# A change to a kernel

A Trainium2 kernel in raw Bass. Each change is traced through the code before it is run; then its result is given, and at the end why.

## The inputs

From the reference program:

~~~python
D_MODEL = 1024
BATCH = 1
SEQ = 512
DEPTH = 2
N_A_LAYERS = DEPTH // 2
N_B_LAYERS = DEPTH - N_A_LAYERS
D_FF = ((8 * D_MODEL // 3 + 255) // 256) * 256
N_FFN_PER_LAYER = 2
POOL_WINDOWS = (2, 4, 8, 16)
POOL_GROUPS = len(POOL_WINDOWS)
POOL_GROUP_DIM = D_MODEL // POOL_GROUPS
ATTN_GROUPS = ((128, 1), (512, 4), (2048, 16))
N_ATTN_GROUPS = len(ATTN_GROUPS)
HEAD_DIM = 64
HEADS_PER_GROUP = D_MODEL // (2 * HEAD_DIM)
QKV_WIDTH = N_ATTN_GROUPS * HEADS_PER_GROUP * HEAD_DIM
O_WIDTH = HEADS_PER_GROUP * HEAD_DIM
ROPE_THETA = 10000.0
N_NORMS_PER_LAYER = 6
RMS_EPS = 1e-6
NEG_BIG = -1e30
CTX_LEN = 256
GRID_W = 64
N_MIXERS = 4
GROUP_W = D_MODEL // N_MIXERS
D_MIX = GROUP_W * N_MIXERS
HG_DK = 64
HG_DV = 64
HG_HEADS = GROUP_W // HG_DV
HG_CHUNK = 64
GA_HEADS = GROUP_W // HEAD_DIM
GA_KV = GA_HEADS // 2
DF_V = 64
DF_QK = DF_V // 2
DF_HEADS = GROUP_W // DF_V
WN_HEADS = GROUP_W // HEAD_DIM
WN_KV = WN_HEADS // 2
WINDOW = 128
Q_BLOCK = 128
LN_EPS = 1e-5
def setup_inputs(seed=0):
    out = dict(first_inputs(seed))
    for name, value in second_inputs(seed + 1).items():
        if name != "x":
            out[name + "_2"] = value
    return out
def setup_inputs(seed=0):
    import zlib
    import numpy as np
    out = dict(_drawn_inputs(seed))
    spreads = {}
    factors = {'ctx_2': 8.0,
     'c_ctx_2': 4.564,
     'b_ada_2': 7.286,
     'hg_lb_logits_2': 8.0,
     'hg_norm_g_2': 8.0,
     'ga_q_norm_g_2': 8.0,
     'ga_k_norm_g_2': 8.0,
     'df_lambda_2': 8.0,
     'df_subln_g_2': 8.0,
     'wn_sink_2': 8.0}
    for name, (base, spread) in spreads.items():
        noise = np.random.default_rng([zlib.crc32(name.encode()), seed]).standard_normal(out[name].shape)
        drawn = base * np.exp(spread * noise) if base else spread * noise
        out[name] = __import__('jax').numpy.asarray(drawn.astype(out[name].dtype))
    for name, factor in factors.items():
        out[name] = (out[name] * factor).astype(out[name].dtype)
    return out
~~~

## The kernel

This version passes the check below. Parts that the changes do not touch are left out, as marked.

~~~python
import math
from contextlib import ExitStack, nullcontext
import numpy as np
import concourse.bass as bass
from concourse import mybir
from concourse.alu_op_type import AluOpType as ALU
F32 = mybir.dt.float32
F32R = mybir.dt.float32r
BF16 = mybir.dt.bfloat16
I32 = mybir.dt.int32
ACT = mybir.ActivationFunctionType
AX = mybir.AxisListType
P = 128
D = 1024
KC = D // P
# ... lines 16 to 36 left out
FOUR = 4 * P
# ... lines 38 to 62 left out
def constants():
# ... lines 64 to 69 left out
    for d in range(P):
        first = (d // 32) % 2 == 0
        m[d + 32 if first else d - 32, d] = -1.0 if first else 1.0
# ... lines 73 to 77 left out
    for h in (16, 8):
# ... lines 79 to 83 left out
        first = ((p // h) % 2 == 0)[:, None]
        c[f"cos{h}"], c[f"sin{h}"] = np.cos(ang), np.where(first, -1.0, 1.0) * np.sin(ang)
# ... lines 86 to 100 left out
        (s >> (l + 1) == tt >> (l + 1)) & ((s >> l) % 2 == 0) & ((tt >> l) % 2 == 1) for l in range(NLOW - 1)]
    back = [s == tt] + [
        (s >> (l + 1) == tt >> (l + 1)) & ((s >> l) % 2 == 1) & ((tt >> l) % 2 == 0) for l in range(NLOW - 1)]
    levels = np.stack([np.stack(low, 1), np.stack(back, 1)], 1).reshape(P, -1).astype(np.float32)
# ... lines 105 to 113 stand in the diff
V_AT = (0, 0, 1, 0, 1, 1)
def tile_plan():
    plan = []
    def ffn(layer, i):
        f0 = 0
        for part in FF_PARTS:
            for j in range(part):
                plan.append(("cols", "ffn_w_gate", (layer, i), (f0 + j) * P))
                plan.append(("cols", "ffn_w_up", (layer, i), (f0 + j) * P))
            for m in range(KC):
                plan.append(("down", (layer, i), f0, part, m))
                if (layer, i) in ADA_FFNS and part != FF_PARTS[-1]:
                    n = sum(t[0] == "ada" for t in plan)
                    plan.append(("ada", n // 4, n % 4))
            f0 += part
    def pool():
        plan.extend(("cols", "pool_w_in", (0,), m * P) for m in range(KC))
        plan.extend(("group", g) for g in (0, 2))
        plan.extend(("cols", "pool_w_out", (0,), m * P) for m in range(KC))
    def attention():
        for hp in range(A_HEADS // 2):
            for g in range(3):
                plan.append(("cols", "attn_w_q", (0,), (g * 4 + hp) * P))
                plan.append(("cols", "w_k", (), (g * 4 + hp) * P))
                plan.append(("cols", "w_v", (), (g * 4 + hp) * P))
        plan.extend(("attn_o", m) for m in range(0, KC, 2))
    def mixers(layer):
        w = lambda c: plan.append(("cols", "w_in_2", (layer,), c * P))
        heads = lambda base, hp: plan.append(("heads", layer, base * P, hp))
# ... lines 143 to 145 left out
        for what, a in ATTEND_TILES:
            kind, hp = ATTENDS[a]
            if kind == "diff":
                w(dict(q=12, k=14, v=16, g=26)[what] + hp)
            elif what in "kv":
                w(dict(k=10, v=11)[what] + (10 if kind == "window" else 0))
            else:
                heads((8 if kind == "global" else 18) if what == "q" else (24 if kind == "global" else 28), hp)
        plan.extend(("mix_o", layer, m) for m in range(KC))
# ... lines 155 to 160 left out
    for layer in range(DEPTH):
# ... lines 162 to 165 left out
LOADED = [n for n, ada in enumerate(IS_ADA) if not ada]
NS = len(LOADED)
def even_runs(first, blocks):
    at = lambda b: [LOADED[first + 4 * b + j] for j in range(4)]
    b = 0
    while b < blocks:
        e, step = b + 1, None
        while e < blocks:
            d = {y - x for x, y in zip(at(e - 1), at(e))}
            if d not in ({4}, {8}) or (step is not None and d != {step}):
                break
            step = min(d)
            e += 1
        yield b, e - b, step or 4
# ... lines 180 to 182 left out
def lay_out_tiles(a):
    out = np.zeros((NT, P, KC, P), np.float32)
    for n, t in enumerate(tile_plan()):
        if t[0] == "cols":
            w = a[t[1]][t[2]][:, t[3]:t[3] + P]
        elif t[0] == "down":
            w = a["ffn_w_down"][t[1]][t[2] * P:(t[2] + t[3]) * P, t[4] * P:(t[4] + 1) * P]
        elif t[0] == "ada":
            layer, at = divmod(t[1] * FOUR, 3 * D)
            w = a["w_ada_2"][layer][t[2] * 2 * P:(t[2] + 1) * 2 * P, at:at + FOUR].reshape(2, P, 4, P).transpose(0, 2, 1, 3)
        elif t[0] == "heads":
            w = a["w_in_2"][t[1]][:, t[2]:t[2] + 2 * P].reshape(D, 4, HEAD)[:, [t[3], t[3] + 2]].reshape(D, P)
        elif t[0] == "mix_o":
            w = a["w_out_2"][t[1]][:, t[2] * P:(t[2] + 1) * P].reshape(4, 4, HEAD, P)
            w = np.stack([w[0], w[1][[0, 2, 1, 3]], w[2], w[3][[0, 2, 1, 3]]])
        elif t[0] == "group":
# ... lines 199 to 217 left out
def dilated_units():
    units = []
    for i in range(LQ):
        for h in range(2):
# ... lines 222 to 224 left out
            units.append((i, h, blocks))
    return units
def score_units(a, layer):
    kind, units = ATTENDS[a][0], []
    nq = NQ if layer < DEPTH - 1 else LQ
    heads = 2 if kind == "diff" else 1
    count = 2 * heads
    def unit(tiles, masks, h, of_ctx):
        if kind == "diff":
            lanes = [(HEAD * h + HEAD // 2 * m, HEAD // 2) for m in range(2)]
        else:
            lanes = [(HEAD * h_, HEAD) for h_ in range(2)]
        i = tiles[0][0]
        at = (i if not of_ctx or i >= LQ else nq + i) * count
        units.append(dict(tiles=tiles, masks=masks, lanes=lanes, n=tiles[0][3], h=2 * h, at=at, of_ctx=of_ctx, below=(nq + i) * count))
    for i in range(0, nq, 2):
        for h in range(heads):
            unit([(i + t, t * CTX, SEQ, CTX) for t in range(2)], [], h, True)
        for t in range(i, min(i + 2, LQ)):
            lo, hi = (max(t - 1, 0), min(t + 2, LQ)) if kind == "window" else (0, LQ)
            masks = [((j - lo) * P, "wprev" if j < t else "wnext") for j in range(lo, hi) if j != t and kind == "window"]
            for h in range(heads):
                unit([(t, 0, lo * P, (hi - lo) * P)], masks, h, False)
    return units
def value_groups(a, layer):
    kind, groups = ATTENDS[a][0], []
    for j in (LQ, LQ + 1):
        groups.append(dict(j=j, q0=0, n=SEQ, masks=[]))
    for j in range(LQ):
        lo, hi = (max(j - 1, 0), min(j + 2, LQ)) if kind == "window" else (0, LQ)
        masks = [((i - lo) * P, "wnext" if i > j else "wprev") for i in range(lo, hi) if i != j and kind == "window"]
        groups.append(dict(j=j, q0=lo * P, n=(hi - lo) * P, masks=masks))
    if layer < DEPTH - 1:
        for j in (LQ, LQ + 1):
            groups.append(dict(j=j, q0=SEQ, n=CTX, masks=[]))
    w = HEAD // 2 if kind == "diff" else HEAD
    out = [dict(g, m=m, lanes=[(HEAD * h + at, w, h) for h in range(2)]) for g in groups for m, at in enumerate(range(0, HEAD, w))]
    for i, g in enumerate(out):
        mine = [k for k, o in enumerate(out) if (o["q0"] == SEQ) == (g["q0"] == SEQ)]
# ... lines 264 to 340 stand in the diff
        self.n = {}
    def take(self, name, k=1):
        at = self.n.get(name, 0)
        self.n[name] = at + k
        return at
    def at(self, name):
        return self.n.get(name, 0)
# ... lines 348 to 352 left out
def build(nc, wts, par, con, tab, masks, levels, pos, x, ctx_in, out, scratch, stop=None):
    ctx = ExitStack()
    with ctx:
# ... lines 356 to 385 left out
        def mask(name):
            return mk[:, MASKS.index(name) * P:(MASKS.index(name) + 1) * P]
# ... lines 388 to 414 left out
        taken = sem("taken")
# ... lines 416 to 436 left out
        fv_ready, v_ready, aux_full, aux_done = sem("fv_ready"), sem("v_ready"), sem("aux_full"), sem("aux_done")
# ... lines 438 to 451 left out
        for layer in range(DEPTH):
            PHASES += [("ada", layer), ("scan", layer, 0), ("scan", layer, 1), ("attend", layer), ("mix", layer)]
        PHASES = PHASES[:stop]
        H_TOTAL = KC * (1 + sum(p[0] in ("ffn", "pool", "dilated", "mix") for p in PHASES))
# ... lines 456 to 464 left out
        LAST = len(ATTENDS) - 1
# ... lines 466 to 469 left out
        def fill_bank(fill):
            return 2 if fill in PROLOGUE and PROLOGUE.index(fill) % 2 else 4
        def lanes_of(a):
            return 4 if ATTENDS[a][0] == "diff" else 2
        def of_unit(v, a, u, at=None):
# ... lines 475 to 543 left out
        def halves(v, l):
# ... lines 545 to 558 left out
        def x_parts(layer=None):
# ... lines 560 to 594 left out
        def _(pool):
# ... lines 596 to 630 left out
            def low_parts(parts, ready):
                for src, hi, lo in parts:
                    pool.wait_ge(part_hi, c.take("part") + 1)
# ... lines 634 to 647 left out
        def _(act):
# ... lines 649 to 672 left out
            def loop_tiles(n0, blocks, after):
                for b, times, step in even_runs(n0 + 2, blocks):
                    with turns(act, times) as i:
                        for j in range(4):
# ... lines 677 to 679 left out
                            act.wait_ge(raw_in[at % RAW], i * (16 * step // RAW) + 16 * (at // RAW + 1))
# ... lines 681 to 700 left out
            def high_parts(parts):
                for src, hi, lo in parts:
                    act.wait_ge(part_ready, c.take("part") + 1)
                    act.activation(hi, src, ACT.Copy).then_inc(part_hi, 1)
            def h_squares():
                base = c.at("h")
# ... lines 707 to 711 left out
            def ffn(layer, i):
                h_squares()
                for part in FF_PARTS:
                    def silu(i, n, j):
                        if j % 2 == 0:
                            act.wait_ge(taken, i * 4 + (n + 1))
# ... lines 718 to 720 left out
                    if part != FF_PARTS[-1]:
                        tiles_loop(KC)
                exp_ln_tables()
                for m in range(KC):
                    tile()
                    if m:
                        act.wait_ge(taken, c.at("tile") - 1 + 4)
                        square(fo[:, m - 1, :])
                act.wait_ge(taken, c.at("tile") + 4)
# ... lines 730 to 743 left out
            def attend_dilated(scale):
                units = attention()
                q, k, v, p, pt, o = buffers()
                u0, g0 = c.at("unit"), c.at("group")
                ends = []
                for u in units:
                    ends.append(g0 + len(groups(u)) + (ends[-1] - g0 if ends else 0))
                def evacuate(i):
                    for b, blocks in enumerate(groups(units[i])):
# ... lines 753 to 760 left out
                for i, u in enumerate(units):
                    n = len(u["blocks"]) * P
                    act.wait_ge(neg_ready, u0 + i + 1)
                    if i >= len(p):
                        act.wait_ge(pt_full, ends[i - len(p)])
# ... lines 766 to 769 left out
                evacuate(len(units) - 1)
                c.take("unit", len(units))
            def dilated():
# ... lines 773 to 789 left out
                norm(taken, lambda k: n - 4 + k // 2 + 1 + 4, lambda k: fo[:, k, :])
# ... lines 791 to 802 left out
            def decays(s, t, way, layer):
# ... lines 804 to 808 left out
                last = t * P + (P - 1 if way == 0 else 0)
                act.activation(qi[s % 3], b, ACT.Exp)
                ins = act.activation(kd[s % 2], b, ACT.Exp, scale=-1.0, bias=sz[:, last:last + 1])
# ... lines 812 to 824 left out
            def scan(layer, hp):
                for j, what in enumerate("qgfif"):
                    n = tile()
                    if what in "qg":
                        v = (sq_q if what == "q" else sg)[:, 0:tokens(what, layer)]
                        act.wait_ge(taken, n + 1 + 4)
# ... lines 831 to 834 left out
                for way in range(2):
# ... lines 836 to 841 left out
                    for i in range(-1, NQ):
                        if i + 1 < NQ:
                            decays(s0 + i + 1, tiles_[i + 1], way, layer)
                        if i >= 0 and has_output(tiles_[i], layer):
# ... lines 846 to 849 left out
                            for rows, cols, l in far_products(way):
                                ins = act.activation(far[n % 2][rows, :, cols], ps[rows, 6:8, cols.start:cols.stop], ACT.Copy)
# ... lines 852 to 858 left out
            def head_rstd_of(fill, n_tok):
                act.wait_ge(aux_full, c.take("aux") + 1)
                b = banks(fill_bank(fill), n_tok)
                own(act.activation(b, b, ACT.Ln, bias=eps_c, scale=1.0 / HEAD))
                act.activation(b, b, ACT.Exp, scale=-0.5).then_inc(head_rstd, 1)
            def gate_silu(n_tok):
                act.wait_ge(gate_in, c.take("gate") + 1)
# ... lines 866 to 873 stand in the diff
                    n_tok = tokens(what, layer)
                    if what == "g":
                        gate_silu(n_tok)
                    elif ATTENDS[a][0] == "global" and what in "kq":
                        head_square(a, what, n_tok)
                def finish(fill):
                    what, a = fill
                    if what == "v":
                        c.take("aux")
                    elif ATTENDS[a][0] == "global" and what in "kq":
                        head_rstd_of(fill, tokens(what, layer))
                def exps(a, i):
                    u, scale = score_units(a, layer)[i], scale_of(ATTENDS[a][0])
                    act.wait_ge(negm_ready, c.take("scores") + 1)
                    m, d = of_unit(negm, a, u), of_unit(den2, a, u)
                    for t, (_, col_, _, n) in enumerate(u["tiles"]):
# ... lines 890 to 893 left out
                def rows(a):
                    n_i, n_l = out_tiles(layer), lanes_of(a)
                    act.wait_ge(scores_done, c.at("scores"))
                    if ATTENDS[a][0] == "window":
                        sunk = slice(LQ * n_l, (n_i + LQ) * n_l)
                        act.activation(esink[:, sunk], esink[:, sunk], ACT.Exp)
                    act.wait_ge(shrink_in, c.take("rows") + 1)
                    act.activation(shrink[:, 0:LQ * n_l], shrink[:, 0:LQ * n_l], ACT.Exp).then_inc(shrunk, 1)
                    act.wait_ge(den_given, c.at("rows"))
# ... lines 903 to 905 left out
                def weights(a, i):
                    g, scale = value_groups(a, layer)[i], scale_of(ATTENDS[a][0])
# ... lines 908 to 914 left out
                def end(a):
                    if ATTENDS[a][0] != "diff":
                        return
                    n_q = out_tiles(layer) * P
                    act.wait_ge(v_used, c.at("item"))
                    act.activation(osq[:, 0:n_q], banks(0, n_q), ACT.Square).then_inc(osq_ready, 1)
                    act.wait_ge(orms_full, c.take("orms") + 1)
# ... lines 922 to 928 stand in the diff
            def mix(layer):
                for m in range(KC):
                    tile()
                for k in range(KC):
# ... lines 933 to 951 left out
            run = dict(ffn=ffn, pool=pool, keep=keep, dilated=dilated, ada=ada_phase, scan=scan, attend=attend_phase, mix=mix)
# ... lines 953 to 955 left out
        def _(pe):
# ... lines 957 to 963 left out
            def mm3(outs, s, k, hi, lo, cols, start, stop):
                for w, x_, first, last in ((wh, hi, start, False), (wh, lo, False, False), (wl, hi, False, stop)):
                    for out_, at in zip(outs, cols):
                        ins = pe.matmul(out_, w[:, s, k * P:(k + 1) * P], x_(k, at), start=first, stop=last)
                return ins
            def settle():
                if c.at("tile"):
                    pe.wait_ge(taken, c.at("tile") + 4)
            def tiles_loop(n0, times, kn, hi, lo):
                with pe.Fori(0, times) as i:
                    for j in range(4):
                        pe.wait_ge(lo_done, i * 4 + (n0 + j + 1))
                        pe.wait_ge(taken, i * 4 + (n0 + j + 1))
# ... lines 977 to 979 left out
            def chunks(k, kn, hi, lo):
                tiles_loop(c.take("tile", k // 4 * 4), k // 4, kn, hi, lo)
                for j in range(k % 4):
                    n = tile()
                    pe.wait_ge(taken, n + 1)
# ... lines 985 to 991 left out
            def pair():
                n = tile()
                pe.wait_ge(taken, n + 3)
                return n, [2 * (n % 2), 2 * (n % 2) + 1]
            def down_and_ada(part):
                n0, g0 = c.take("tile", KC), c.take("ada group", KC // 4)
                with pe.Fori(0, KC // 4) as i:
                    for j in range(4):
                        n, at = n0 + j, LOADED[n0 + j] + 1
                        pe.wait_ge(lo_done, i * 4 + (n + 1))
                        pe.wait_ge(taken, i * 4 + (n + 1))
                        for k in range(part):
                            ins = mm3([ps[:, n % 4, 0:SEQ]], n % SPLIT, k, a_hi, a_lo, [0], k == 0, k == part - 1)
# ... lines 1005 to 1034 left out
            def first_two(tiles):
                n0, x0 = c.take("tile", 2), c.take("x", KC)
                pe.wait_ge(lo_done, n0 + 2)
                for k in range(KC):
                    pe.wait_ge(x_ready, x0 + k + 1)
                    for j, (bb, rr) in enumerate(tiles):
# ... lines 1041 to 1049 left out
            def ffn(layer, i):
# ... lines 1051 to 1053 left out
                for number, part in enumerate(FF_PARTS):
                    chunks(2 * part - (2 if number == 0 else 0), KC, x_hi, x_lo)
                    wait_a(part)
                    if part != FF_PARTS[-1]:
                        if has_ada(layer, i):
                            down_and_ada(part)
                        else:
                            chunks(KC, part, a_hi, a_lo)
                for m in range(KC):
                    n = tile()
                    pe.wait_ge(taken, n + 1)
                    for k in range(part):
                        ins = mm3([ps[:, n % 4, :]], n % SPLIT, k, a_hi, a_lo, [0], k == 0, k == part - 1)
# ... lines 1067 to 1092 left out
            def settle_but_this(n):
                pe.wait_ge(taken, n + 4)
            def attend_dilated():
                units = attention()
# ... lines 1097 to 1099 left out
                def scores(i):
                    u = units[i]
                    if i >= 2:
                        pe.wait_ge(p_ready, u0 + i - 1)
                    if i >= 1 and over(u) and over(units[i - 1]):
                        pe.wait_ge(p_ready, u0 + i)
                    for b, n in key_runs(i, u):
                        g, j, _ = u["blocks"][b]
                        masked = [a for a in range(b, b + n) if u["blocks"][a][2] is not None]
                        out_ = slot(i, u)[:, b * P:(b + n) * P]
                        ins = pe.matmul(out_, q(u, g), k(u, g, j, n), start=True, stop=not masked, skip_group_check=True)
                        for a in masked:
                            ins = pe.matmul(slot(i, u)[:, a * P:(a + 1) * P], mask("ident"), mask(u["blocks"][a][2]),
                                            start=False, stop=a == masked[-1], skip_group_check=True)
                    ins.then_inc(s_full, 1)
                def transposes(i):
                    u = units[i]
                    pe.wait_ge(p_ready, u0 + i + 1)
                    for b, blocks in enumerate(groups(u)):
# ... lines 1119 to 1124 left out
                        evacuated.append((name, c.at(name)))
                        for a, blk in enumerate(blocks):
                            ins = pe.transpose(ps[:, g % 2, a * P:(a + 1) * P], p[i % len(p)][:, blk * P:(blk + 1) * P], ident)
                        ins.then_inc(pt_full, 1)
                def values(i, last_group):
                    u = units[i]
# ... lines 1131 to 1135 left out
                    for b, (g, j, m) in enumerate(u["blocks"]):
                        ins = pe.matmul(o_psum, pt[i % 2][:, b * P:(b + 1) * P], v(u, g, j), start=b == 0, stop=b == n - 1)
                    ins.then_inc(o_full, 1)
                scores(0)
                ends = []
                for i in range(len(units)):
                    if i + 1 < len(units):
                        scores(i + 1)
                    transposes(i)
                    ends.append(len(evacuated))
                    if i >= 1:
                        values(i - 1, ends[i - 1])
                values(len(units) - 1, ends[-1])
                c.take("unit", len(units))
# ... lines 1150 to 1159 left out
            def dilated():
# ... lines 1161 to 1164 left out
                for hp in range(A_HEADS // 2):
                    settle()
                    for g in range(3):
                        for what in range(3):
                            n = tile()
                            pe.wait_ge(taken, n + 1)
# ... lines 1171 to 1176 left out
                            if what:
                                pe.wait_ge(taken, n + 4)
# ... lines 1179 to 1186 left out
                for m in range(0, KC, 2):
                    n, bb = pair()
                    for b in range(2):
                        for k in range(4):
                            blk = b * 4 + k
                            for w, x_, first, last in ((wh, ah, k == 0, False), (wh, al, False, False), (wl, ah, False, k == 3)):
                                ins = pe.matmul(ps[:, bb[b], :], w[:, n % SPLIT, blk * P:(blk + 1) * P],
                                                x_[:, (KC + k) * SEQ:(KC + k + 1) * SEQ], start=first, stop=last)
# ... lines 1195 to 1205 left out
            def products(s, t, way, full):
                pe.wait_ge(ops_ready, s + 1)
                if full:
# ... lines 1209 to 1223 left out
                    for h in range(2):
                        r = slice(HEAD * h, HEAD * (h + 1))
                        for rows, cols, l in far_products(way):
                            ins = pe.matmul(ps[rows, 6 + h, cols], level(s, l)[r, rows], level(s, l)[r, cols], start=True, stop=True)
# ... lines 1228 to 1231 left out
            def step(s, t, full):
# ... lines 1233 to 1245 left out
            def scan(layer, hp):
                if hp == 0:
                    settle()
                    n = c.at("tile")
                    first_two([([2 * ((n + j) % 2), 2 * ((n + j) % 2) + 1], runs(tokens(what, layer))) for j, what in enumerate("qg")])
                for j, what in enumerate("qgfif"):
# ... lines 1252 to 1256 left out
                for way in range(2):
# ... lines 1258 to 1260 left out
                    for i in range(-1, NQ):
                        if i + 1 < NQ:
                            products(s0 + i + 1, tiles_[i + 1], way, has_output(tiles_[i + 1], layer))
                        if i >= 0:
                            step(s0 + i, tiles_[i], has_output(tiles_[i], layer))
                get(d2p, "d2p")
                turn_outputs(so, out_tiles(layer), 6)
            def add_mask(lanes, name, last):
                for out_ in lanes:
# ... lines 1270 to 1284 stand in the diff
                    what, a = fill
                    at = fill_bank(fill) * 512
                    if what == "v":
                        pe.wait_ge(fv_ready, c.take("fv") + 1)
                        for i in range(NQ):
                            ins = pe.transpose(flat[:, at + i * P:at + (i + 1) * P], fv2[:, i * P:(i + 1) * P], ident)
                        c.take("aux")
                        ins.then_inc(aux_full, 1)
                    elif ATTENDS[a][0] == "global" and what in "kq":
# ... lines 1294 to 1296 left out
                        c.take("aux")
                        ins.then_inc(aux_full, 1)
                def scores(a, i):
                    (qh, ql), (kh, kl) = parts_of(Q_AT[a]), parts_of(K_AT[a])
                    u = score_units(a, layer)[i]
                    if i == 0:
                        c.take("parts", len(FIRST_TILES[a]))
                        pe.wait_ge(parts_ready, c.at("parts"))
                        pe.wait_ge(lrow_ready, c.at("rows"))
                        pe.wait_ge(o_free, c.at("ended"))
                        if a == 0:
                            pe.wait_ge(exp_done, c.at("item"))
                    pe.wait_ge(scores_done, c.take("scores"))
                    for q_tile, col_, tok, n in u["tiles"]:
                        for number, (x_, y_) in enumerate(((qh, kh), (qh, kl), (ql, kh))):
                            for lane, (r0, w) in enumerate(u["lanes"]):
                                ins = pe.matmul(ps[:, 6 + lane, col_:col_ + n], x_[r0:r0 + w, q_tile * P:(q_tile + 1) * P], y_[r0:r0 + w, tok:tok + n],
                                                start=number == 0 and col_ == 0, stop=number == 2 and not u["masks"], skip_group_check=True)
                    for number, (col_, name) in enumerate(u["masks"]):
                        ins = add_mask([ps[:, 6 + lane, col_:col_ + P] for lane in range(2)], name, number == len(u["masks"]) - 1)
                    ins.then_inc(scores_full, 1)
                def rows(a):
                    pe.wait_ge(lcol_ready, c.take("rows") + 1)
                    for i in range(out_tiles(layer)):
                        ins = pe.transpose(flat[:, 6 * 512 + i * P:6 * 512 + (i + 1) * P], lcol[:, i * P:(i + 1) * P], ident)
                    ins.then_inc(lt_full, 1)
                def weights(a, i):
                    (qh, ql), (kh, kl) = parts_of(Q_AT[a]), parts_of(K_AT[a])
                    g = value_groups(a, layer)[i]
                    if i == 0:
                        pe.wait_ge(lrow_ready, c.at("rows"))
                        c.take("v", sum(w == "v" for w, of in ATTEND_TILES if of == a))
                        pe.wait_ge(v_ready, c.at("v"))
                        pe.wait_ge(taken, c.at("attend base") + len(PROLOGUE) - 1 + 4)
                        pe.wait_ge(aux_done, c.at("aux"))
                        pe.wait_ge(exp_done, c.at("item"))
                    c.take("item", 2)
                    if i >= rounds(a):
                        pe.wait_ge(exp_done, c.at("item") - 2 * rounds(a))
                    outs = [ps[:, weight_bank(a, i, lane), 0:g["n"]] for lane in range(2)]
                    q = slice(g["q0"], g["q0"] + g["n"])
                    key = slice(g["j"] * P, (g["j"] + 1) * P)
                    for number, (x_, y_) in enumerate(((kh, qh), (kl, qh), (kh, ql), (None, None))):
                        for lane, (r0, w, h) in enumerate(g["lanes"]):
                            r = slice(r0, r0 + w)
                            stat, mov = (ones_r[r, :], lrow[r, q]) if x_ is None else (x_[r, key], y_[r, q])
                            ins = pe.matmul(outs[lane], stat, mov, start=number == 0, stop=number == 3 and not g["masks"], skip_group_check=True)
                            if number == 3 and not g["masks"]:
                                ins.then_inc(st_full, 1)
                    for number, (at_, name) in enumerate(g["masks"]):
                        ins = add_mask([o_[:, at_:at_ + P] for o_ in outs], name, number == len(g["masks"]) - 1)
                    if g["masks"]:
                        ins.then_inc(st_full, 2)
                def values(a, i):
                    g = value_groups(a, layer)[i]
                    if i == 0:
                        pe.wait_ge(o_free, c.at("ended"))
                    for lane, (r0, w, h) in enumerate(g["lanes"]):
                        t = c.take("value")
                        pe.wait_ge(exp_done, t + 1)
                        vv = (nlv if g["m"] else v2)[V_AT[a]][:, g["j"] * P + HEAD * h:g["j"] * P + HEAD * (h + 1)]
                        pe.matmul(flat[HEAD * h:HEAD * (h + 1), g["q0"]:g["q0"] + g["n"]], vv, pring[t % len(pring)][:, 0:g["n"]],
                                  start=g["first"], stop=g["last"], skip_group_check=True).then_inc(v_used, 1)
                def end(a):
                    c.take("ended")
                    if ATTENDS[a][0] == "diff":
                        pe.wait_ge(osq_ready, c.take("osq") + 1)
                        pe.wait_ge(lrow_ready, c.at("rows"))
                        for b, (at_, w) in enumerate(runs(out_tiles(layer) * P)):
# ... lines 1366 to 1372 stand in the diff
            def mix(layer):
                wait_a(KC)
                settle()
                n_tok = out_tiles(layer) * P
# ... lines 1377 to 1380 left out
                for k in range(KC):
                    get(d2p, "d2p")
                    for b, (at, w) in enumerate(runs(n_tok)):
                        ins = pe.matmul(ps[:, 4 + b, 0:w], ones, hc[:, k, at:at + w], start=k == 0, stop=k == KC - 1)
                give(ins, p2d, "p2d")
                for k in range(KC):
                    get(a2p, "a2p")
                    for b, (at, w) in enumerate(runs(n_tok)):
# ... lines 1389 to 1392 left out
            run = dict(ffn=ffn, pool=pool, keep=lambda: None, dilated=dilated, ada=lambda layer: None, scan=scan, attend=attend_phase, mix=mix)
# ... lines 1394 to 1396 left out
        def _(dve):
# ... lines 1398 to 1416 left out
            def took(ins, n):
                ins.then_inc(taken, 1)
                dve.wait_ge(taken, n + 5)
# ... lines 1420 to 1426 left out
            def to_parts(parts, ready, name, form):
                x0 = c.take(name, KC)
                for k, (t, hi, lo) in enumerate(parts):
# ... lines 1430 to 1445 left out
            def down_loop(first, with_ada=False):
                n0 = c.take("tile", KC)
                with dve.Fori(0, KC // 4) as i:
                    for j in range(4):
# ... lines 1450 to 1453 left out
                        if first:
                            dve.tensor_copy(dst, src).then_inc(taken, 1)
                        else:
                            dve.tensor_tensor(dst, dst, src, ALU.add).then_inc(taken, 1)
                    if with_ada:
                        g = c.at("ada group")
                        rows = ada_rows[:, bass.ds(i * FOUR + g % 4 * FOUR, FOUR)]
                        dve.wait_ge(ada_done, i * 4 + 4 * (g + 1))
                        dve.tensor_copy(rows, ps[0:2, 6, :]).then_inc(ada_taken, 1)
                if with_ada:
                    c.take("ada group", KC // 4)
                dve.wait_ge(taken, n0 + KC + 4)
            def ffn_phase(layer, i):
                x_from_h(norm_gain(layer, 4 * i))
                for number, part in enumerate(FF_PARTS):
                    n0 = c.take("tile", 2 * part)
                    s0, o0, a0 = c.take("sil", part), c.take("own", part), c.take("a", part)
                    with dve.Fori(0, part // 2) as it:
                        for j in range(2):
# ... lines 1473 to 1476 left out
                            dve.tensor_tensor(tt[:, j, :], sil[:, j, :], ps[:, (n0 + 2 * j + 1) % 4, :], ALU.mult).then_inc(taken, 2)
                            dve.wait_ge(taken, it * 4 + (n0 + 2 * j + 6))
# ... lines 1479 to 1481 left out
                    dve.wait_ge(a_ready, a0 + part)
                    if number < len(FF_PARTS) - 1:
                        down_loop(number == 0, has_ada(layer, i))
# ... lines 1485 to 1495 left out
            def pool():
                x_from_h(norm_gain(0, 2))
                own(dve.memset(pads[:, :, 0:PAD], 0.0))
                for m in range(KC):
# ... lines 1500 to 1502 left out
                    step, src = 1, 0
                    while step < w:
                        dst = 1 if src != 1 else 2
                        own(dve.tensor_tensor(pads[:, dst, PAD:], pads[:, src, PAD:], pads[:, src, PAD - step:PAD + SEQ - step], ALU.add))
                        src, step = dst, 2 * step
# ... lines 1508 to 1548 left out
            def attend_dilated(scale):
                units = attention()
# ... lines 1551 to 1588 left out
            def dilated():
# ... lines 1590 to 1593 left out
                for hp in range(A_HEADS // 2):
                    for g in range(3):
                        for what in range(3):
# ... lines 1597 to 1602 left out
                            if what:
                                get(p2d, "p2d")
                                last = qk1[:, 2 * g + what - 1, :]
# ... lines 1606 to 1617 left out
            def ada_phase(layer):
# ... lines 1619 to 1626 left out
                if layer == 0:
# ... lines 1628 to 1634 left out
                    for l in range(DEPTH):
                        for a in range(2):
                            one = col("dfl", (l * 4 + 2 * a) * 32, 32)
# ... lines 1638 to 1652 left out
            def finish(layer, gates, gain, chunk):
# ... lines 1654 to 1672 left out
            def operands(s, t, way, full):
                dve.wait_ge(decay_ready, s + 1)
                b = slice(t * P, (t + 1) * P)
                last = P - 1 if way == 0 else 0
                own(dve.tensor_copy(sd[:, s % 4:s % 4 + 1], qi[s % 3][:, last:last + 1]))
                if full:
                    dve.tensor_tensor(qi[s % 3], qi[s % 3], sq_q[:, b], ALU.mult)
                    for l in range(LEVELS):
                        w = halves(level(s, l), l)
                        k_, q_ = halves(sk[:, b], l)[way], halves(sq_q[:, b], l)[1 - way]
# ... lines 1683 to 1744 left out
            def scan(layer, hp):
                for j, (what, dst) in enumerate(zip("qgfif", (sq_q, sg, sz, so, sz2))):
# ... lines 1747 to 1772 left out
                finish(layer, sg, col("hgn", layer), hp)
            def fill_take(a, layer, what):
                kind, n_tok = ATTENDS[a][0], tokens(what, layer)
# ... lines 1776 to 1780 left out
                elif what == "g":
                    took(dve.tensor_copy(sg2[:, 0:n_tok], src), n)
                    dve.sem_inc(gate_in, 1)
                elif kind == "global":
# ... lines 1785 to 1794 left out
            def fill_end(a, layer, what):
                kind, n_tok = ATTENDS[a][0], tokens(what, layer)
                if what == "g":
                    return
                if what == "v":
                    dve.wait_ge(aux_full, c.take("aux") + 1)
                    v = v2[V_AT[a]]
                    own(dve.tensor_copy(v, banks(fill_bank((what, a)), TOK)))
                    dve.sem_inc(aux_done, 1)
                    if kind == "diff":
                        own(dve.tensor_scalar(nlv[V_AT[a]], v, lamc[:, layer:layer + 1], None, ALU.mult))
                    dve.sem_inc(v_ready, 1)
# ... lines 1807 to 1809 left out
                if kind == "global":
                    c.take("aux")
# ... lines 1812 to 1814 left out
                    dve.sem_inc(aux_done, 1)
# ... lines 1816 to 1820 left out
                own(dve.tensor_tensor(tbuf, tbuf, tb[:, z + SEQ:z + 2 * SEQ], ALU.mult))
                own(dve.tensor_tensor(ta, ta, tbuf, ALU.add))
                own(dve.tensor_copy(hi[:, 0:SEQ], ta))
                c.take("parts")
# ... lines 1825 to 1832 stand in the diff
                def scores(a, i):
                    kind, hp = ATTENDS[a]
                    u, scale = score_units(a, layer)[i], scale_of(kind)
                    dve.wait_ge(scores_full, c.take("scores") + 1)
                    n_t = len(u["tiles"])
                    both = ps[:, 6:8, 0:n_t * u["n"]].rearrange("p a (t n) -> p a t n", t=n_t)
                    m = of_unit(negm, a, u)
                    own(dve.tensor_reduce(m, both, AX.X, ALU.max))
                    if not u["of_ctx"]:
                        dve.wait_ge(negm_ready, c.at("scores") - 1)
                        ins = dve.scalar_tensor_tensor(m, m, -scale, of_unit(negm, a, u, u["below"]), ALU.mult, ALU.min)
                    elif kind == "window":
                        sinks = pr[:, PAR_AT["sink"] + layer * 4 + hp:PAR_AT["sink"] + layer * 4 + hp + 3:2]
                        sinks = sinks.unsqueeze(2).to_broadcast([P, 2, n_t])
                        own(dve.scalar_tensor_tensor(m, m, scale, sinks, ALU.mult, ALU.max))
                        own(dve.tensor_tensor(of_unit(esink, a, u), sinks, m, ALU.subtract))
                        ins = dve.tensor_scalar(m, m, -1.0, None, ALU.mult)
                    else:
                        ins = dve.tensor_scalar(m, m, -scale, None, ALU.mult)
                    ins.then_inc(negm_ready, 1)
                def rows(a):
                    kind, scale = ATTENDS[a][0], scale_of(ATTENDS[a][0])
                    n_i, n_l = out_tiles(layer), lanes_of(a)
                    near_, ctx_ = slice(0, LQ * n_l), slice(n_i * n_l, (n_i + LQ) * n_l)
                    dve.wait_ge(negm_ready, c.at("scores"))
# ... lines 1858 to 1860 left out
                    dve.wait_ge(shrunk, c.take("rows") + 1)
# ... lines 1862 to 1866 left out
                    dve.wait_ge(lnd_ready, c.at("rows"))
# ... lines 1868 to 1873 left out
                    of = lambda v: v.rearrange("p (i a) -> p i a", a=n_l)
                    dve.tensor_copy(to[:, :, :, 0], of(hcol[:, 0:cols].bitcast(F32)))
                    dve.tensor_tensor(to[:, :, :, 1], of(nr), of(hcol[:, 0:cols].bitcast(F32)), ALU.subtract).then_inc(lcol_ready, 1)
                def end(a):
                    kind, hp = ATTENDS[a]
                    n_q = out_tiles(layer) * P
                    dve.wait_ge(gate_ready, c.take("gate") + 1)
                    c.take("item", 2 * len(value_groups(a, layer)))
                    dve.wait_ge(v_used, c.at("item"))
                    t = sg2[:, 0:n_q]
                    if kind == "diff":
                        dve.wait_ge(orms_ready, c.take("orms") + 1)
                        own(dve.scalar_tensor_tensor(t, t, col("dfg", layer), banks(6, n_q), ALU.mult, ALU.mult))
                    own(dve.tensor_tensor(t, banks(0, n_q), t, ALU.mult))
# ... lines 1888 to 1894 stand in the diff
            def mix(layer):
                n = out_tiles(layer) * P
                for m in range(KC):
                    t = area((4 + m % 2) * TOK, TOK)
                    take_wide(t, n)
                    for s, (at, w) in enumerate(((0, SEQ), (SEQ, n - SEQ))):
# ... lines 1901 to 1927 left out
            dve.sem_inc(taken, 4)
            dve.sem_inc(h_ready, KC)
            c.take("h", KC)
            run = dict(ffn=ffn_phase, pool=pool, keep=lambda: None, dilated=dilated, ada=ada_phase, scan=scan, attend=attend_phase, mix=mix)
# ... lines 1932 to 1948 left out
def program(nc, arrays, stop=None):
    args = []
    for name in _PROGRAM_INPUTS:
        v = arrays[name]
        args.append(nc.dram_tensor(name + "_dram", v.shape, mybir.dt.from_np(v.dtype), kind="ExternalInput").ap())
# ... lines 1954 to 1964 left out
~~~

## The check

Each version is built for the chip and then run in the instruction-level simulator with its race detector on. The run must end, and the outputs must be finite and agree with the reference within bounds. A version can fail by a data race, a semaphore race, a deadlock, NaN or inf, wrong values, a read of memory that it has not written, or a refusal by the build. The simulator fills memory that was never written with NaN and refuses most reads of bytes that still belong to an earlier tile. The race detector takes semaphore waits and drains, with what follows from them, as order. Queue order serves between TensorE's matmuls and transposes, except in the row-tile case below; on another engine it does not order a compute instruction's write after an earlier compute instruction's read, whatever the distance. It also counts as data races, when nothing orders them, two engines on one PSUM bank and 32-partition quadrant, reads included; two matmuls from different row tiles of one tiling mode into one bank and quadrant; and two Pool instructions in which different Q7 cores both read or both write the same 16 partitions, the cores being counted from each operand's start partition. A wait on an engine's compute instruction covers its earlier compute instructions. Most reads of SBUF or PSUM bytes last written under another tensor's name are refused, padding included.

## Change 1, to the kernel above

~~~diff
--- before.py
+++ after.py
@@ -105,9 +105,9 @@
     return con, masks, levels
 ATTENDS = (("global", 0), ("global", 1), ("diff", 0), ("diff", 1), ("window", 0), ("window", 1))
 FIRST_TILES = ("kq", "q", "qk", "qk", "qk", "q")
-PROLOGUE = [("k", 0), ("q", 0), ("v", 0), ("q", 1), ("g", 0)]
-BESIDE = [[("q", 2), ("k", 2)], [("v", 2), ("g", 1), ("q", 3), ("k", 3)], [("v", 3), ("g", 2), ("q", 4), ("k", 4)],
-          [("v", 4), ("g", 3), ("q", 5)], [("g", 4)], [("g", 5)]]
+PROLOGUE = [("k", 0), ("q", 0), ("v", 0), ("q", 1), ("q", 2)]
+BESIDE = [[("k", 2), ("g", 0), ("v", 2)], [("g", 1), ("q", 3), ("k", 3), ("v", 3)], [("q", 4), ("g", 2), ("k", 4)],
+          [("q", 5), ("g", 3), ("v", 4)], [("g", 4)], [("g", 5)]]
 ATTEND_TILES = PROLOGUE + [t for f in BESIDE for t in f]
 Q_AT = (5, "e1", 4, 5, 6, "e0")
 K_AT = (6, 6, "e0", 7, "e1", "e1")
@@ -264,77 +264,79 @@
         g["first"], g["last"] = i == mine[0], i == mine[-1]
     return out
 def attend_steps(layer):
-    steps, late = [], []
-    def add(*step):
-        if step[0] == "scores":
-            flush()
-        steps.append(step)
-        if step[0] == "scores":
-            late.append(("exps", *step[1:]))
-        elif step[0] in ("half", "weights"):
-            flush()
-    def flush():
-        while late:
-            steps.append(late.pop())
-    units = [[("scores", a, u) for u in range(len(score_units(a, layer)))] for a in range(len(ATTENDS))]
-    def fill_steps(fills):
-        return [("half", f, part) for f in fills for part in range(2)]
-    def half(step):
-        add(*step)
-        if step[2] and step[1][0] != "g":
-            return [("finish", step[1])]
-        return []
-    ends = []
-    first = units[0][:]
-    for step in fill_steps(PROLOGUE):
-        ended = half(step)
-        for e in ends:
-            add(*e)
-        ends = ended
-        if PROLOGUE.index(step[1]) > 1 and first and (step[1][0], step[2]) != ("v", 0):
-            add(*first.pop(0))
-    halves = fill_steps(BESIDE[0])
-    for one in first:
-        add(*one)
-        if len(first) - first.index(one) == 1:
-            ends += half(halves.pop(0))
-    flush()
-    add("rows", 0)
-    ends += half(halves.pop(0))
+    steps, ends = [], []
+    def scores(a, u):
+        steps.extend([("scores", a, u), ("exps", a, u)])
+    def quarter(f, part):
+        steps.append(("quarter", f, part))
+        if part == 3 and f[0] != "g":
+            ends.append(("finish", f))
+    def finishes():
+        steps.extend(ends)
+        ends.clear()
+    quarters = lambda fills: [(f, part) for f in fills for part in range(4)]
+    units = [len(score_units(a, layer)) for a in range(len(ATTENDS))]
+    for f, part in quarters(PROLOGUE[:2]):
+        quarter(f, part)
+        if part == 1:
+            finishes()
+    done = 0
+    for number, (f, part) in enumerate(quarters(PROLOGUE[2:])):
+        quarter(f, part)
+        if part == 1:
+            finishes()
+        if number % 2 and number > 1 and done < units[0]:
+            scores(0, done)
+            done += 1
+    beside = quarters(BESIDE[0])
+    while done < units[0]:
+        scores(0, done)
+        finishes()
+        done += 1
+        if done < units[0]:
+            quarter(*beside.pop(0))
+            quarter(*beside.pop(0))
+    quarter(*beside.pop(0))
+    finishes()
+    quarter(*beside.pop(0))
+    finishes()
+    steps.append(("rows", 0))
+    quarter(*beside.pop(0))
+    finishes()
     for a in range(len(ATTENDS)):
-        last = a == len(ATTENDS) - 1
-        n = len(value_groups(a, layer))
+        n, last = len(value_groups(a, layer)), a == len(ATTENDS) - 1
         if a:
-            halves = fill_steps(BESIDE[a])
-        tail = halves.pop() if len(halves) > 1 else None
-        scores = [] if last else units[a + 1]
-        add("weights", a, 0)
+            beside = quarters(BESIDE[a])
+        tail = beside.pop()
+        m = 0 if last else units[a + 1]
+        wait = 2 if a == 3 else 0
+        due = [[u for u in range(m) if wait + u * (n - 1 - wait) // m == i] for i in range(n)]
+        fill = [[q for j, q in enumerate(beside) if j * n // len(beside) == i] for i in range(n)]
         for i in range(n):
+            if i == 0:
+                steps.append(("weights", a, 0))
+            for u in due[i][:1]:
+                scores(a + 1, u)
             if i + 1 < n:
-                add("weights", a, i + 1)
-            for e in ends:
-                add(*e)
-            ends = []
-            mine = [s for u, s in enumerate(scores) if u * (n - 2) // len(scores) == i]
-            here = [s for j, s in enumerate(halves) if j * (n - 1) // len(halves) == i]
-            while mine or here:
-                if mine and (i or not here):
-                    add(*mine.pop(0))
-                if here:
-                    ends += half(here.pop(0))
+                steps.append(("weights", a, i + 1))
+            finishes()
+            before = len(fill[i]) // 2 if len(due[i]) > 1 else 0
+            for q in fill[i][:before]:
+                quarter(*q)
+            for u in due[i][1:]:
+                scores(a + 1, u)
             if i == n - 1 and not last:
-                flush()
-                for e in ends:
-                    add(*e)
-                ends = []
-                add("rows", a + 1)
-            add("values", a, i)
-        flush()
-        if tail:
-            ends += half(tail)
-        add("end", a)
-    for e in ends:
-        add(*e)
+                for q in fill[i]:
+                    quarter(*q)
+                finishes()
+                steps.append(("rows", a + 1))
+            steps.append(("values", a, i))
+            if i < n - 1 or last:
+                for q in fill[i][before:]:
+                    quarter(*q)
+        quarter(*tail)
+        steps.append(("end", a))
+    finishes()
     return steps
 class Tally:
     def __init__(self):
@@ -866,8 +868,8 @@
                 act.activation(sg2[:, 0:n_tok], sg2[:, 0:n_tok], ACT.Silu).then_inc(gate_ready, 1)
                 exp_ln_tables()
             def attend_phase(layer):
-                def half(fill, part):
-                    if part == 0:
+                def quarter(fill, part):
+                    if part < 3:
                         return
                     what, a = fill
                     tile()
@@ -922,7 +924,7 @@
                     b = banks(6, n_q)
                     own(act.activation(b, b, ACT.Ln, bias=eps_c, scale=1.0 / HEAD))
                     act.activation(b, b, ACT.Exp, scale=-0.5).then_inc(orms_ready, 1)
-                run_ = dict(half=half, finish=finish, exps=exps, rows=rows, weights=weights, end=end)
+                run_ = dict(quarter=quarter, finish=finish, exps=exps, rows=rows, weights=weights, end=end)
                 for step, *at in attend_steps(layer):
                     if step in run_:
                         run_[step](*at)
@@ -1270,15 +1272,15 @@
                     ins = pe.matmul(out_, mask("ident"), mask(name), start=False, stop=last, skip_group_check=True)
                 return ins
             def attend_phase(layer):
-                def half(fill, part):
+                def quarter(fill, part):
                     n, cols, bank = c.at("tile"), runs(tokens(fill[0], layer)), fill_bank(fill)
                     if part == 0:
                         pe.wait_ge(lo_done, n + 1)
                         pe.wait_ge(taken, n + (3 if fill in PROLOGUE else 4))
                         pe.wait_ge(aux_done, c.at("aux"))
-                    for k in range(part * KC // 2, (part + 1) * KC // 2):
+                    for k in range(part * KC // 4, (part + 1) * KC // 4):
                         ins = mm3([ps[:, bank + b, 0:w] for b, (_, w) in enumerate(cols)], n % SPLIT, k, m_hi, m_lo, cols, k == 0, k == KC - 1)
-                    if part:
+                    if part == 3:
                         ins.then_inc(tile_done, 1)
                         c.take("tile")
                 def finish(fill):
@@ -1366,7 +1368,7 @@
                             ins = pe.matmul(ps[:, 6 + b, 0:w], const("blk"), osq[:, at_:at_ + w], start=True, stop=True)
                         ins.then_inc(orms_full, 1)
                 c.n["attend base"] = c.at("tile")
-                run_ = dict(half=half, finish=finish, scores=scores, rows=rows, weights=weights, values=values, end=end)
+                run_ = dict(quarter=quarter, finish=finish, scores=scores, rows=rows, weights=weights, values=values, end=end)
                 for step, *at in attend_steps(layer):
                     if step in run_:
                         run_[step](*at)
@@ -1825,8 +1827,8 @@
                 dve.tensor_tensor(lo[:, 0:SEQ], ta, hi[:, 0:SEQ].bitcast(F32), ALU.subtract).then_inc(parts_ready, 1)
                 dve.wait_ge(parts_ready, c.at("parts"))
             def attend_phase(layer):
-                def half(fill, part):
-                    if part:
+                def quarter(fill, part):
+                    if part == 3:
                         fill_take(fill[1], layer, fill[0])
                 def finish(fill):
                     fill_end(fill[1], layer, fill[0])
@@ -1888,7 +1890,7 @@
                     dve.sem_inc(o_free, 1)
                     y = 2 * ["scan", "global", "diff", "window"].index(kind) + hp
                     split(t, ahk(y, TOK)[:, 0:n_q], alk(y, TOK)[:, 0:n_q], a_ready, "a")
-                run_ = dict(half=half, finish=finish, scores=scores, rows=rows, end=end)
+                run_ = dict(quarter=quarter, finish=finish, scores=scores, rows=rows, end=end)
                 for step, *at in attend_steps(layer):
                     if step in run_:
                         run_[step](*at)
~~~

### Trace

1. The diff, hunk by hunk.
- Tile order: `("q", 2)` joins `PROLOGUE` in place of `("g", 0)`. `BESIDE` becomes k2 g0 v2 / g1 q3 k3 v3 / q4 g2 k4 / q5 g3 v4 / g4 / g5. This touches fill banks 2 and 4, part slots, V slots, and the counts `parts`, `v` and `aux`.
- `attend_steps`: halves become quarters, `exps` directly follows `scores`, and the places of `finish`, `rows` and the tail change.
- ACT `half` becomes `quarter`: it returns for parts 0 to 2 and does its work at part 3.
- PE `half` becomes `quarter`: two k values per part (`KC // 4`), with `tile_done` at part 3.
- DVE `half` becomes `quarter`: `fill_take` at part 3.
- Three `run_` dictionaries are renamed to match.

2. Quarter loops. With KC = 8, `range(part * KC // 4, (part + 1) * KC // 4)` gives k = 0,1 / 2,3 / 4,5 / 6,7. `k == 0` starts the group and `k == KC - 1` stops it, so each k is used once. `c.take("tile")` happens at part 3 on PE and `tile()` at part 3 on ACT; DVE calls `fill_take` there. The three engines agree on one tile per fill.

3. Do the `parts` counts still select the right tiles? `FIRST_TILES` gives cumulative 2, 3, 5, 7, 9, 10. The new order of q/k fills is k0 q0 | q1 | q2 k2 | q3 k3 | q4 k4 | q5, which agrees. For a = 3, `wait = 2` delays `scores(4, 0)` to i = 2. That matters because k4 part 3 is the tail of a = 2 and its `finish` comes in the first trip of a = 3. It lands before the first `scores(4, 0)`, so that wait can be met.

4. Prologue banks. `fill_bank` gives k0:4, q0:2, v0:4, q1:2, q2:4. finish(k0) falls after q0 part 1, before v0 part 0 in bank 4. finish(q0) falls after v0 part 1, before q1 in bank 2. finish(v0) falls after q1 part 1, before q2 in bank 4; q2 part 0 then meets `pe.wait_ge(aux_done, c.at("aux"))`. Each bank reuse is behind that wait and `taken, n + 3`. finish(q1) follows q2 part 1, and `weights(0, 0)` waits `aux_done` and `taken` before it uses weight banks. The definition of `weight_bank` is left out.

5. First scores. `number % 2 and number > 1` starts scores at v0 part 3. finish(q0) came at number 1, so two parts are ready. In the prologue numbers 3, 5, 7, 9, 11 give five score units. The remaining units run in the `while done < units[0]` loop, whose first `finishes()` emits q2. k2 finishes during or before a = 0, hence before `scores(2, 0)` in a = 1.

6. Slot reuse. `V_AT = (0, 0, 1, 0, 1, 1)`: v3 goes into V slot 0, which a = 1 reads. Could v3 overwrite it early? v3 part 3 is the tail of a = 1, so its `finish` comes after `end(1)`, where DVE runs `dve.wait_ge(v_used, c.at("item"))`. The copy into `v2[0]` is therefore behind the last read. q3 at slot 5 is behind `end(0)`, q4 at slot 6 behind `end(1)`, and q5 at "e0" behind `end(2)` in the same manner. What occupied slot 4 before q2 is in left-out lines.

7. `sg2`. g0 is now taken beside a = 0 and g1 beside a = 1, after `end(0)` has read the old gate. DVE order with its own waits, plus `gate_ready`, covers both.

8. `rows(a + 1)` placement. The largest due index is `wait + (m - 1) * (n - 1 - wait) // m`, at most n - 2, so every `scores(a + 1)` precedes `rows(a + 1)` at i = n - 1. `scores(a + 1, 0)` now comes before `weights(a, 1)`, and it waits `lrow_ready` for rows a, already placed. That order is possible.

9. When must each v be finished? PE `weights(a, 0)` has `c.take("v", sum(w == "v" for w, of in ATTEND_TILES if of == a))` and then `pe.wait_ge(v_ready, c.at("v"))`. In the first layer the needed values are 1 at a = 0, 1 at a = 1, 2 at a = 2, 3 at a = 3 and 4 at a = 4.
- v0: finished in the prologue.
- v2: its part 3 is the tail of a = 0, so it finishes in a = 1; needed at a = 2. Met.
- v3: tail of a = 1, finished in a = 2; needed at a = 3. Met.
- v4: `BESIDE[3]` is `[("q", 5), ("g", 3), ("v", 4)]`, so `tail = beside.pop()` is `(("v", 4), 3)`.

10. The v4 order in steps. At the end of a = 3: `quarter(*tail)` appends v4 part 3 and puts `("finish", ("v", 4))` in `ends`; then `("end", 3)` is appended. The last `finishes()` is outside the loop over a, so nothing is emitted there. For a = 4, i = 0 the list goes: `("weights", 4, 0)`, possibly `scores(5, 0)`, `("weights", 4, 1)`, then `finishes()`, which emits finish(v4).

11. Can `v_ready` reach 4 without that step? The printed increment is `dve.sem_inc(v_ready, 1)` in `fill_end`, once per v. It follows `dve.wait_ge(aux_full, c.take("aux") + 1)`, and `aux_full` for v4 is raised by the transposes in PE's own `finish`. PE reaches those only after `weights(4, 0)`. So PE waits for v_ready 4 while its value stays 3: PE waits on DVE, and DVE's `fill_end` waits on PE's later instruction. The Trainium skill's hang page names an unsatisfiable set of semaphore waits as a usual cause of a kernel-level hang.

12. Could the old order have hidden this? There v4 was first in `BESIDE[3]` and q5 was the tail, so v4's finish came well inside a = 3. The reordering moves it behind `weights(4, 0)`, which waits for it. The cycle does not depend on timing, since it lies in one engine's program order.

13. Weighing. The certain fault is the wait of step 11, first met in the fifth attend of layer 0. The reuse checks of steps 4, 6 and 7 closed as far as the printed lines show, and no race earlier in the printed lines was found. The forecast is that PE stops at `weights(4, 0)` and the run deadlocks.

Verdict before the run: it deadlocks (chance of passing: 4 in 100).

### Result

The version deadlocked.

~~~text
DeadlockException: Deadlock detected!
simulate(): machine quiescent with 11 timeline(s) still parked — deadlock:
  Core 0: PE waits for DVE, DVE waits for PE.
  The program has branches, so an instruction said to be still to come may never run.
  Core 0: PE is stuck at I-16704 (EventSemaphore, just before kernel.py:1345): v_ready (Sem160) is 3 and must be >= 4. DVE I-25815 (EventSemaphore, just before kernel.py:1842) would add 1, but comes 6 instructions after I-25804, where DVE is stuck; 4 more instructions would add to it.
  Core 0: DVE is stuck at I-25804 (TensorReduce, kernel.py:1842): scores_full (Sem152) is 49 and must be >= 50. PE I-16729 (Matmult, kernel.py:1315) would add 1, but comes 23 instructions after I-16704, where PE is stuck; 54 more instructions would add to it.
  Core 0: SP is stuck at I-27697 (FusedRegOps, just before kernel.py:576): lo_done (Sem107) is 360 and must be >= 361. PL I-1730 (TensorTensor, kernel.py:611) adds 1 on each pass of its loop, and PL is stuck in that loop at I-1738
~~~

## Trying a fix

Steps 9 to 11 found this. PE at kernel.py:1345 needs v_ready 4 but has 3, because the finish of v4 follows `weights(4, 0)`. DVE is parked at scores_full 49 of 50, that is `scores(5, 0)`. The repair must finish v4 inside a = 3, before any other fill reuses bank 4.

~~~diff
--- before.py
+++ after.py
@@ -108,5 +108,5 @@
 PROLOGUE = [("k", 0), ("q", 0), ("v", 0), ("q", 1), ("q", 2)]
 BESIDE = [[("k", 2), ("g", 0), ("v", 2)], [("g", 1), ("q", 3), ("k", 3), ("v", 3)], [("q", 4), ("g", 2), ("k", 4)],
-          [("q", 5), ("g", 3), ("v", 4)], [("g", 4)], [("g", 5)]]
+          [("q", 5), ("v", 4), ("g", 3)], [("g", 4)], [("g", 5)]]
 ATTEND_TILES = PROLOGUE + [t for f in BESIDE for t in f]
 Q_AT = (5, "e1", 4, 5, 6, "e0")
~~~

With g3 as tail, v4's last quarter falls in trip 7 of 16 in the first layer and trip 5 of 12 in the second. The next trip finishes v4 before g3 part 0 writes bank 4, and long before `weights(4, 0)`. V slot 1 was released by `end(2)`. Tile counts do not change. What remains is a fault in the later attends, the mix phase or left-out buffers that the deadlock hid. Chance of passing: 80 in 100.

The patched version passed the check.

The run confirms that putting v4 before g3 cures the deadlock with no added wait; it was not run on a chip. Only the swapped places of v4 and g3 are given up. The try's "must finish v4 inside a = 3" is too strong: for this wait, a `finishes()` at the start of a = 4, before `("weights", 4, 0)`, would do as well, though no run tested it. The forecast's trips are wrong: 11 quarters give trips 10 of 16 and 7 of 12.

## Why change 1 failed

A wait can be met only if the step that raises its semaphore does not itself depend on a later instruction of the waiting engine. The rule follows from the code's shared step list and the message. Before the change v4 led `BESIDE[3]`, and its `finish` came within a = 3. A chip would hang too: the Trainium skill's page on debugging hangs lists unsatisfiable semaphore waits as a cause.

The trace in hindsight. The trace's forecast was right. Steps 9 to 11 decided it.

Step 10's "possibly `scores(5, 0)`" is certain: with `wait` 0, unit 0 gives i = 0. Step 11 names `fill_end` as DVE's wait; that dependency is real, but DVE parked earlier, in `scores(5, 0)`, on `scores_full`. Step 12's "it lies in one engine's program order" is too narrow: the cycle runs through the order of both PE and DVE, though it still does not depend on timing.

Step 8 is false at "`scores(a + 1, 0)` now comes before `weights(a, 1)`" for a = 3: `wait` is 2, so it comes at i = 2, after `weights(3, 2)`.

Steps 4 and 6 left `weight_bank` and slot 4 open in left-out lines. The patched version passed the check with both as they are. No second fault showed.

To carry over. When a step list shared by several engines is reordered, check for each wait that the step raising its semaphore can be reached without a later step of the waiting engine, especially for a last item whose finish is deferred into the next round. Placing the raising step before the waiting step in the list is a plain way to get this; a later place is safe only where nothing on its path depends on what the waiting engine does after the wait.
